# Start-up rework: weight loads moved to the sync queue as fp32 with on-chip casts, and the first chunk's matmuls regrouped

A Trainium2 kernel in Tile, reviewed for correctness before it was run.

## The reference

~~~python
import numpy as np
def setup_inputs():
    batch, m, k, n = 16, 512, 1024, 768
    return {
        "x": np.random.randn(batch, m, k).astype(np.float32),
        "weight": np.random.randn(k, n).astype(np.float32),
        "gamma": np.ones(n, dtype=np.float32),
        "beta": np.zeros(n, dtype=np.float32),
        "eps": np.float32(1e-5),
    }
def reference(x: np.ndarray, weight: np.ndarray, gamma: np.ndarray,
              beta: np.ndarray, eps: float) -> np.ndarray:
    y = np.matmul(x, weight)
    mean = np.mean(y, axis=(0, 1), keepdims=True)
    var = np.var(y, axis=(0, 1), keepdims=True)
    y_norm = (y - mean) / np.sqrt(var + eps)
    return (gamma * y_norm + beta).astype(np.float32)
import numpy as _np_drawn
_drawn = setup_inputs
def setup_inputs():
    _np_drawn.random.seed(243028848)
    return _drawn()
~~~

## The kernel before

This version passed the check below.

~~~python
from contextlib import ExitStack
import concourse.bass as bass
import concourse.tile as tile
from concourse import bass_utils, mybir
from concourse.masks import make_identity
from concourse._compat import with_exitstack
@with_exitstack
def kernel_body(
    ctx: ExitStack,
    tc: tile.TileContext,
    x: bass.AP,
    weight: bass.AP,
    gamma: bass.AP,
    beta: bass.AP,
    eps: float,
    out: bass.AP,
):
    nc = tc.nc
    f32 = mybir.dt.float32
    bf16 = mybir.dt.bfloat16
    AF = mybir.ActivationFunctionType
    ALU = mybir.AluOpType
    B, M0, K = x.shape
    Kw, N = weight.shape
    assert K == Kw
    M = B * M0
    P = 128
    NT = N // P
    KQ = K // 4
    CH = 512
    RT = CH // P
    C = M // CH
    QR = 256
    QPC = CH // QR
    JW = KQ // 64
    WAKE = 30
    FILL = 8
    EARLY = 5
    SHORT = 2
    GA = 3
    COLS = (0, 5, 10, 15)
    NA = GA * P
    PAD = 29
    WIDE = 7
    HELD = 1
    GY = 3
    x_flat = x.flatten_outer_dims()
    out_flat = out.flatten_outer_dims()
    singles = ctx.enter_context(tc.tile_pool(name="singles", bufs=1))
    xtpool = ctx.enter_context(tc.tile_pool(name="xtpool", bufs=C - EARLY))
    ypool = ctx.enter_context(tc.tile_pool(name="ypool", bufs=C + (NT - GA) * 2 + 1))
    sqpool = ctx.enter_context(tc.tile_pool(name="sqpool", bufs=4))
    psum = ctx.enter_context(tc.tile_pool(name="psum", bufs=8, space=bass.MemoryType.PSUM))
    last = {}
    def seq(bi):
        ins = bi.ins
        prev = last.get(ins.engine)
        if prev is not None:
            tc.add_manual_dep(
                ins, prev,
                mybir.DependencyInfo(mybir.DependencyClass.NoSync, mybir.DependencyReason.DATA),
                reason="order",
            )
        last[ins.engine] = ins.name
        return bi
    RING = 3 * CH // 32 * KQ // 2
    gamma_sb = singles.tile([P, NT], f32)
    beta_sb = singles.tile([P, NT], f32)
    scale = singles.tile([P, NT], f32)
    shift = singles.tile([P, NT], f32)
    ident = singles.tile([P, P], bf16)
    ring = singles.tile([P, RING], f32)
    w_sb = singles.tile([P, JW, 2, N], bf16)
    eps_sb = singles.tile([P, 1], f32)
    seq(nc.vector.memset(eps_sb, float(eps)))
    idle_sb = sqpool.tile([P, CH], bf16, tag="sq")
    seq(nc.vector.memset(idle_sb, 0.0))
    ones = singles.tile([P, P], f32)
    seq(nc.vector.memset(ones, 1.0 / M))
    full = singles.tile([P, P], f32)
    seq(nc.vector.memset(full, 1.0))
    sum1 = singles.tile([P, NA], f32)
    sum2 = singles.tile([P, NA], f32)
    sum3 = singles.tile([P, NA], f32)
    for acc in (sum1, sum2, sum3):
        seq(nc.vector.memset(acc, 0.0))
    stats = singles.tile([P, GA * len(COLS) + (NT - GA) * C + PAD, 6], f32)
    ngamma = singles.tile([P, NT], f32)
    nscale = singles.tile([P, 1], f32)
    fin = singles.tile([P, 21], f32)
    msq = singles.tile([P, GA], f32)
    mv = singles.tile([P, NT, 2], f32)
    std = singles.tile([P, NT], f32)
    tmp = singles.tile([P, NT], f32)
    rstd = singles.tile([P, 1], f32)
    warm = singles.tile([P, 1], f32)
    seq(nc.scalar.activation(warm, eps_sb, AF.Sqrt))
    xs, xT, py, ygrp, yrow, ops, ost, aff = {}, {}, {}, {}, {}, {}, {}, {}
    turns = []
    head = [0]
    def piece(words):
        if head[0] + words > RING:
            head[0] = 0
        head[0] += words
        return ring[:, head[0] - words:head[0]]
    def load_affine():
        seq(nc.vector.memset(gamma_sb, 0.0))
        seq(nc.vector.memset(beta_sb, 0.0))
        for nt in range(NT):
            seq(nc.sync.dma_start(gamma_sb[:, nt:nt + 1], gamma[nt * P:(nt + 1) * P, None]))
            seq(nc.sync.dma_start(beta_sb[:, nt:nt + 1], beta[nt * P:(nt + 1) * P, None]))
    def load_w(jw, jw1):
        rows = weight.rearrange("(i jw c e) n -> i c jw (e n)", i=4, jw=JW, e=2)
        dst = w_sb.rearrange("p jw e n -> p jw (e n)")
        for i in range(4):
            seq(nc.gpsimd.dma_start(dst[32 * i:32 * i + 32, jw:jw1], rows[i, :, jw:jw1]))
    def wake(count):
        idle_ps = psum.tile([P, CH], f32, tag="b")
        for _ in range(count):
            seq(nc.tensor.matmul(idle_ps, idle_sb[:, 0:P], idle_sb, start=True, stop=True))
    def load_x(m0, rows):
        x_bf = piece(rows // 32 * KQ // 2).bitcast(bf16).rearrange("p (t k) -> p t k", k=KQ)
        xs[m0] = x_bf
        src = x_flat[m0:m0 + rows].rearrange("(t r) k -> r t k", r=32)
        for i in range(4):
            seq(nc.gpsimd.dma_start(x_bf[32 * i:32 * i + 32], src[:, :, KQ * i:KQ * (i + 1)]))
    def turn_x(m0, t0, jw0=0, jw1=JW):
        c, half = divmod((m0 + 32 * t0) // QR, QPC)
        if c not in xT:
            xT_sb = xtpool.tile([P, JW, CH, 2], bf16, tag="xT")
            xT[c] = xT_sb
        src = xs[m0][:, t0:t0 + QR // 32].rearrange("p t k -> p (t k)").bitcast(f32)
        src = src.rearrange("p (t jw c) -> p t jw c", jw=JW, c=32)
        dst = xT[c].rearrange("p jw m e -> p (jw m e)").bitcast(f32)
        dst = dst.rearrange("p (jw q t r) -> p q t jw r", jw=JW, q=QPC, r=32)
        seq(nc.vector.transpose(dst[:, half, :, jw0:jw1], src[:, :, jw0:jw1]))
    def bank(key):
        if key not in py:
            y_ps = psum.tile([P, CH], f32, tag="b")
            py[key] = y_ps
        return py[key]
    def mm_rows(c, s, jws=range(JW)):
        y_ps = bank(("row", c, s))[:, 0:NA]
        for jw in jws:
            for e in range(2):
                seq(nc.tensor.matmul(
                    y_ps, xT[c][:, jw, s * P:(s + 1) * P, e], w_sb[:, jw, e, 0:NA],
                    start=(jw == 0 and e == 0), stop=(jw == JW - 1 and e == 1),
                    skip_group_check=True,
                ))
    def mm(nt, c, jws=range(JW), q0=0, q1=QPC):
        y_ps = bank((nt, c))[:, q0 * QR:q1 * QR]
        for jw in jws:
            for e in range(2):
                seq(nc.tensor.matmul(
                    y_ps, w_sb[:, jw, e, nt * P:(nt + 1) * P], xT[c][:, jw, q0 * QR:q1 * QR, e],
                    start=(jw == 0 and e == 0 and q0 == 0), stop=(jw == JW - 1 and e == 1),
                    skip_group_check=True,
                ))
                if turns:
                    turn_one()
    def square(c, s):
        sq_sb = sqpool.tile([P, NA], f32, tag="sq")
        py["sq", c, s] = sq_sb
        seq(nc.scalar.activation(sq_sb, py["row", c, s][:, 0:NA], AF.Square))
    def add_squares(c, s):
        eng, acc = (nc.vector, sum3) if s == RT - 1 and c < C - 3 else (nc.gpsimd, sum2)
        seq(eng.tensor_add(acc, acc, py.pop(("sq", c, s))))
    def add_rows(c, s):
        seq(nc.vector.tensor_add(sum1, py["row", c, s][:, 0:NA], sum1))
    def keep_rows(c, s):
        if c not in yrow:
            y_sb = ypool.tile([P, RT, NA], bf16, tag="y")
            yrow[c] = y_sb
        seq(nc.scalar.copy(yrow[c][:, s], py.pop(("row", c, s))[:, 0:NA]))
    def merge_rows():
        seq(nc.gpsimd.tensor_add(sum2, sum2, sum3))
    def sums_rows():
        tot_ps = psum.tile([P, CH], f32, tag="b")
        aff["tot"] = tot_ps
        for i, acc in enumerate((sum1, sum2)):
            for a in range(GA):
                seq(nc.tensor.matmul(
                    tot_ps[:, i * GA + a:i * GA + a + 1], acc[:, a * P:(a + 1) * P], ones[:, 0:1],
                    start=True, stop=True, skip_group_check=True,
                ))
    def affine_rows():
        g = slice(0, GA)
        mean, var = mv[:, g, 0], mv[:, g, 1]
        share = len(COLS) / C
        for nt in range(GA):
            seq(nc.vector.bn_aggr(mv[:, nt, :], stats_of(nt)))
        seq(nc.vector.tensor_mul(msq, mean, mean))
        seq(nc.vector.tensor_add(var, var, msq))
        seq(nc.vector.scalar_tensor_tensor(
            mean, mean, share, aff["tot"][:, 0:GA], op0=ALU.mult, op1=ALU.add))
        seq(nc.vector.tensor_mul(msq, mean, mean))
        seq(nc.vector.scalar_tensor_tensor(
            var, var, share, aff["tot"][:, GA:2 * GA], op0=ALU.mult, op1=ALU.add))
        seq(nc.vector.tensor_sub(var, var, msq))
        seq(nc.vector.tensor_scalar(var, var, 0.0, None, op0=ALU.max))
        seq(nc.scalar.activation(std[:, g], var, AF.Sqrt, bias=eps_sb, scale=1.0))
        seq(nc.vector.tensor_mul(tmp[:, g], mean, gamma_sb[:, g]))
        seq(nc.vector.reciprocal(std[:, g], std[:, g]))
        seq(nc.vector.tensor_mul(scale[:, g], std[:, g], gamma_sb[:, g]))
        diag = piece(2 * NA).rearrange("p (i a n) -> p i a n", i=2, n=P)
        aff["diag"] = diag
        for a in range(GA):
            seq(nc.vector.tensor_scalar(diag[:, 0, a], ident, scale[:, a:a + 1], None, op0=ALU.mult))
        seq(nc.vector.tensor_mul(tmp[:, g], tmp[:, g], std[:, g]))
        seq(nc.vector.tensor_sub(shift[:, g], beta_sb[:, g], tmp[:, g]))
    def shift_diag():
        for a in range(GA):
            seq(nc.vector.tensor_scalar(
                aff["diag"][:, 1, a], ident, shift[:, a:a + 1], None, op0=ALU.mult))
    def spread_rows(i):
        a_ps = psum.tile([P, CH], f32, tag="b")
        aff[i] = a_ps[:, 0:NA]
        seq(nc.tensor.matmul(aff[i], full, aff["diag"][:, i], start=True, stop=True))
        if i == 1:
            seq(nc.scalar.copy(sum1, aff[i]))
    def norm_rows(c, s):
        if c >= WIDE and s:
            o_sb = ypool.tile([P, 2, NA], f32, tag="y")
        else:
            o_sb = piece(2 * NA).rearrange("p (s n) -> p s n", n=NA)
        ost["row", c, s] = o_sb
        seq(nc.vector.tensor_mul(
            o_sb, yrow[c][:, s:s + 2], aff[0][:, None, :].to_broadcast([P, 2, NA]),
        ))
    def shift_rows(c, s):
        o_sb = ost["row", c, s]
        seq(nc.gpsimd.tensor_add(o_sb, o_sb, sum1[:, None, :].to_broadcast([P, 2, NA])))
    def store_rows(c, s):
        m0 = c * CH + s * P
        seq(nc.sync.dma_start(
            out_flat[m0:m0 + 2 * P, 0:NA].rearrange("(s p) n -> p s n", p=P),
            ost.pop(("row", c, s)),
        ))
    def y(nt, c):
        key, i = ((nt, c // GY), c % GY) if nt >= GA else ((0, c), nt)
        if key not in ygrp:
            y_sb = ypool.tile([P, GY, CH], bf16, tag="y")
            ygrp[key] = y_sb
        return ygrp[key][:, i]
    def stats_of(nt):
        if nt < GA:
            return stats[:, nt * len(COLS):(nt + 1) * len(COLS)]
        return stats[:, GA * len(COLS) + (nt - GA) * C:GA * len(COLS) + (nt - GA + 1) * C]
    def bn(nt, c):
        if (nt, c) == (NT - 1, C - 2):
            seq(nc.vector.bn_stats(fin[:, 3:9], py[nt, c]))
            return
        i = c if nt >= GA else COLS.index(c)
        seq(nc.vector.bn_stats(stats_of(nt)[:, i, :], py[nt, c]))
    def sum_up():
        seq(nc.vector.memset(fin[:, 0:1], float((C - 2) * CH)))
        seq(nc.vector.bn_aggr(fin[:, 1:3], stats_of(NT - 1)[:, 0:C - 2]))
        seq(nc.vector.tensor_scalar(
            fin[:, 2:3], fin[:, 2:3], float((C - 2) * CH), None, op0=ALU.mult))
    def mm_half(q):
        y_ps = psum.tile([P, CH], f32, tag="b")
        py["half", q] = y_ps[:, 0:QR]
        for jw in range(JW):
            for e in range(2):
                seq(nc.tensor.matmul(
                    y_ps[:, 0:QR], w_sb[:, jw, e, (NT - 1) * P:NT * P],
                    xT[C - 1][:, jw, q * QR:(q + 1) * QR, e],
                    start=(jw == 0 and e == 0), stop=(jw == JW - 1 and e == 1),
                ))
    def bn_half(q):
        seq(nc.vector.bn_stats(fin[:, 9 + 6 * q:15 + 6 * q], py["half", q]))
    def keep_half(q):
        seq(nc.scalar.copy(y(NT - 1, C - 1)[:, q * QR:(q + 1) * QR], py.pop(("half", q))))
    def keep(nt, c):
        seq(nc.scalar.copy(y(nt, c), py.pop((nt, c))))
    def negate_gamma():
        seq(nc.vector.tensor_scalar(ngamma, gamma_sb, -1.0, None, op0=ALU.mult))
    def finish_var(nt):
        one = slice(nt, nt + 1)
        seq(nc.vector.bn_aggr(mv[:, nt, :], stats_of(nt)))
        seq(nc.scalar.activation(std[:, one], mv[:, nt, 1:2], AF.Sqrt, bias=eps_sb, scale=1.0))
        seq(nc.vector.reciprocal(rstd, std[:, one]))
    def finish_affine(nt):
        one = slice(nt, nt + 1)
        seq(nc.scalar.activation(nscale, rstd, AF.Identity, scale=ngamma[:, one]))
        seq(nc.scalar.activation(scale[:, one], rstd, AF.Identity, scale=gamma_sb[:, one]))
        seq(nc.scalar.activation(
            shift[:, one], mv[:, nt, 0:1], AF.Identity, bias=beta_sb[:, one], scale=nscale))
    def finish(nt):
        one = slice(nt, nt + 1)
        src = stats_of(nt) if nt < NT - 1 else fin
        seq(nc.vector.bn_aggr(mv[:, nt, :], src))
        seq(nc.scalar.activation(std[:, one], mv[:, nt, 1:2], AF.Sqrt, bias=eps_sb, scale=1.0))
        seq(nc.vector.scalar_tensor_tensor(
            tmp[:, one], mv[:, nt, 0:1], -1.0, gamma_sb[:, one], op0=ALU.mult, op1=ALU.mult,
        ))
        seq(nc.vector.reciprocal(rstd, std[:, one]))
        seq(nc.vector.tensor_mul(scale[:, one], rstd, gamma_sb[:, one]))
        seq(nc.vector.scalar_tensor_tensor(
            shift[:, one], tmp[:, one], rstd, beta_sb[:, one], op0=ALU.mult, op1=ALU.add,
        ))
    def norm(nt, c, eng):
        if eng == "act":
            seq(nc.scalar.activation(
                y(nt, c), y(nt, c), AF.Identity,
                bias=shift[:, nt:nt + 1], scale=scale[:, nt:nt + 1],
            ))
        else:
            seq((nc.vector if eng == "dve" else nc.gpsimd).tensor_scalar(
                y(nt, c), y(nt, c), scale[:, nt:nt + 1], shift[:, nt:nt + 1],
                op0=ALU.mult, op1=ALU.add,
            ))
    def turn_y(nts, m0, tiles):
        o_ps = psum.tile([P, tiles, len(nts), P], bf16, tag="b")
        ops[nts, m0] = o_ps
        for s in range(tiles):
            c, i = divmod(m0 // P + s, RT)
            for a, nt in enumerate(nts):
                turns.append(((nts, m0), o_ps[:, s, a], y(nt, c)[:, i * P:(i + 1) * P]))
    def turn_one():
        _, dst, src = turns.pop(0)
        seq(nc.tensor.transpose(dst, src, ident))
    def out_copy(nts, m0, eng, late=False):
        while any(k == (nts, m0) for k, _, _ in turns):
            turn_one()
        src = ops.pop((nts, m0)).rearrange("p s a n -> p s (a n)")
        tiles, cols = src.shape[1:]
        if late:
            o_sb = xtpool.tile([P, tiles, cols], f32, tag="xT")
        else:
            o_sb = piece(tiles * cols).rearrange("p (s n) -> p s n", n=cols)
        ost[nts, m0] = o_sb
        if eng == "act":
            seq(nc.scalar.copy(o_sb, src))
        else:
            seq(nc.vector.tensor_copy(o_sb, src))
    def store(nts, m0, tiles):
        seq(nc.sync.dma_start(
            out_flat[m0:m0 + tiles * P, nts[0] * P:(nts[-1] + 1) * P].rearrange(
                "(s p) n -> p s n", p=P),
            ost.pop((nts, m0)),
        ))
    events = []
    def at(t, fn, *args):
        events.append((t, len(events), fn, args))
    Q_US, MM_US, ROW_US = 2.7, 1.75, 1.31
    t = 1.0
    arrive = {}
    order = [("x", 0), ("w", 0, 1), ("x", 1), ("w", 1, 2), ("w", 2, 4)]
    order += [("x", q) for q in range(2, SHORT * QPC)] + [("c", c) for c in range(SHORT, C)]
    for kind, n, *n1 in order:
        if kind == "w":
            at(t, load_w, n, *n1)
            t += 2.1 * (n1[0] - n)
            arrive["w", n] = t + 3.5
            if n1[0] == JW:
                at(t, make_identity, nc, ident)
            continue
        rows = QR if kind == "x" else CH
        m0 = n * rows
        if m0 == M // 2:
            at(t, load_affine)
        at(t if n < SHORT + 2 else t - 2.0, load_x, m0, rows)
        t += Q_US * rows / QR
        for i in range(rows // QR):
            tx = t + 3.2 + 1.3 * i
            if m0 < CH:
                at(tx, turn_x, m0, 0, 0, JW // 2)
                at(tx + 0.1, turn_x, m0, 0, JW // 2, JW)
            else:
                at(tx, turn_x, m0, i * QR // 32)
            for s in range(QR // P):
                arrive[(m0 + i * QR) // P + s] = tx + 1.3
    at(1.0, wake, WAKE)
    pe = 0.0
    def rows_unit(c, s, jws=range(JW), span=ROW_US):
        nonlocal pe
        pe = max(pe, arrive[c * RT + s])
        at(pe, mm_rows, c, s, jws)
        pe += span
        if jws[-1] == JW - 1:
            at(pe + 0.2, square, c, s)
            at(pe + 0.7, add_rows, c, s)
            at(pe + 0.9, add_squares, c, s)
            at(pe + 1.6, keep_rows, c, s)
    def unit(nt, c, span, jws=range(JW)):
        nonlocal pe
        pe = max(pe, arrive[c * RT + RT - 1])
        at(pe, mm, nt, c, jws)
        pe += span
        if jws[-1] == JW - 1:
            at(pe + 0.2, bn, nt, c)
            at(pe + 1.0, keep, nt, c)
    def part(w, q0, q1, jws):
        nonlocal pe
        pe = max(pe, arrive["w", w], arrive[q1 * QR // P - 1])
        for nt in range(NT):
            at(pe, mm, nt, 0, jws, q0, q1)
            pe += MM_US * len(jws) / JW * (q1 - q0) / QPC
    part(0, 0, 1, [0])
    at(pe, wake, FILL)
    part(0, 1, 2, [0])
    part(1, 0, 2, [1])
    pe = max(pe, arrive["w", 2])
    for nt in range(NT):
        unit(nt, 0, MM_US / 2, [2, 3])
    for c in range(1, C):
        if c in COLS:
            for nt in range(GA):
                unit(nt, c, MM_US)
                if c == C - 1 and nt == 1:
                    at(pe, sums_rows)
        else:
            for s in range(RT):
                rows_unit(c, s)
        if c < EARLY:
            for nt in range(GA, NT):
                unit(nt, c, MM_US)
        if c == C - 3:
            at(pe + 2.0, merge_rows)
    S = pe
    at(S - 30.0, negate_gamma)
    at(S + 0.9, affine_rows)
    at(S + 2.4, shift_diag)
    at(S + 4.4, spread_rows, 0)
    at(S + 5.6, spread_rows, 1)
    for nt in range(GA):
        at(S + 5.0, norm, nt, 0, "dve")
    ga = tuple(range(GA))
    tr, tk = S + 4.7, S + 6.3
    for c in range(C):
        if c in COLS:
            for nt in range(GA):
                if c:
                    at(tk - 3.4 + 0.8 * nt, norm, nt, c, "act")
            for s in range(0, RT, 2):
                at(tk + 0.7 * s, turn_y, ga, c * CH + s * P, 2)
                at(tk + 0.7 * s + 1.9, out_copy, ga, c * CH + s * P, "act")
                at(tk + 0.7 * s + 2.7, store, ga, c * CH + s * P, 2)
            tk += 9.6 if c else 7.2
        else:
            for s in range(0, RT, 2):
                at(tr, norm_rows, c, s)
                at(tr + 1.1, shift_rows, c, s)
                at(tr + 3.0, store_rows, c, s)
                tr += 1.85
    def outputs(nt, t0, step):
        for b in range(C // 2):
            tb = t0 + step * b
            if nt == NT - 2 and b >= C // 2 - HELD:
                held.append(b)
                continue
            for i in range(2):
                at(tb - 2.2 + 0.5 * i, norm, nt, 2 * b + i, "act" if tb < tr + 2.0 and i == 0 else "dve")
            at(tb, turn_y, (nt,), 2 * b * CH, 2 * RT)
            at(tb + 2.2, out_copy, (nt,), 2 * b * CH, "act")
            at(tb + 2.3, store, (nt,), 2 * b * CH, 2 * RT)
    def held_outputs(nt, t0):
        for i, b in enumerate(held):
            for j in range(2):
                at(t0 - 3.0 + 0.4 * (2 * i + j), norm, nt, 2 * b + j, "dve")
            at(t0 + 0.05, turn_y, (nt,), 2 * b * CH, 2 * RT)
            at(t0 + 0.7 + 0.1 * i, out_copy, (nt,), 2 * b * CH, "act")
            at(t0 + 0.75 + 0.1 * i, store, (nt,), 2 * b * CH, 2 * RT)
    def last_outputs(nt, t0):
        for c in range(C):
            tb = t0 + 0.6 * c
            at(tb - 1.2, norm, nt, c, "dve")
            at(tb, turn_y, (nt,), c * CH, RT)
            at(tb + 0.5, out_copy, (nt,), c * CH, "act", True)
            at(tb + 0.6, store, (nt,), c * CH, RT)
    held = []
    halves = [range(JW // 2), range(JW // 2, JW)]
    for nt in range(GA, NT):
        for c in range(EARLY, C):
            if (nt, c) == (NT - 1, C - 1):
                for q in range(QPC):
                    at(pe, mm_half, q)
                    pe += 0.9
                    at(pe + 0.2, bn_half, q)
                    at(pe + (0.4 if q == 0 else 1.0), keep_half, q)
                at(pe - 2.4, sum_up)
                continue
            for jws in halves:
                unit(nt, c, MM_US / 2 + (0.12 if nt == GA else 0.17), jws)
        if nt < NT - 1:
            at(pe + 0.55, finish_var, nt)
            at(pe + 1.6, finish_affine, nt)
        else:
            at(pe + 0.55, finish, nt)
        if nt == GA:
            outputs(nt, S + 37.0, 2.3)
        elif nt < NT - 1:
            outputs(nt, pe + 4.6, 1.85)
        else:
            held_outputs(nt - 1, pe)
            last_outputs(nt, pe + 3.0)
    events.sort(key=lambda e: e[:2])
    for _, _, fn, args in events:
        fn(*args)
_INS = ['x', 'weight', 'gamma', 'beta', 'eps']
_OUTS = [((16, 512, 768), 'float32')]
_NUMBERS = {'eps': 9.999999747378752e-06}
def kernel(**inputs):
    import numpy as _np
    import concourse.bacc as _bacc
    import concourse.tile as _tile
    from concourse import mybir as _mybir
    from concourse.bass_utils import run_bass_kernel_spmd as _run
    nc = _bacc.Bacc("TRN2", target_bir_lowering=False, num_devices=1)
    arrays, args = {}, []
    for name in _INS:
        if name in _NUMBERS:
            args.append(_NUMBERS[name])
            continue
        a = _np.ascontiguousarray(inputs[name])
        if a.dtype.kind in "iu":
            a = a.astype(_np.int64)
        arrays[f"in_{name}_dram"] = a
        args.append(nc.dram_tensor(f"in_{name}_dram", a.shape, _mybir.dt.from_np(a.dtype), kind="ExternalInput").ap())
    for i, (shape, dtype) in enumerate(_OUTS):
        dt = _mybir.dt.from_np(_np.dtype(dtype))
        args.append(nc.dram_tensor(f"out_{i}_dram", shape, dt, kind="ExternalOutput").ap())
    with _tile.TileContext(nc) as tc:
        kernel_body(tc, *args)
    r = _run(nc, [arrays], core_ids=[0])
    got = tuple(r.results[0][f"out_{i}_dram"] for i in range(len(_OUTS)))
    return got[0]
~~~

## The change

The change shortens the start of the kernel. The weight is fetched as fp32 on the sync queue into four borrowed `xT` slots and cast to bf16 by the scalar and vector engines, so the gpsimd queue carries only `x` at first. A small gpsimd copy of slice `GATE` holds back the later `x` loads until the third weight slice has landed. The first chunk's matmuls are regrouped so that its first half runs through slices 0 to 2 before the second half begins, with fewer filler matmuls between.

~~~diff
--- before.py
+++ after.py
@@ -33,9 +33,10 @@
     QR = 256
     QPC = CH // QR
     JW = KQ // 64
     WAKE = 30
-    FILL = 8
+    FILL = 4
+    GATE = 2
     EARLY = 5
     SHORT = 2
     GA = 3
     COLS = (0, 5, 10, 15)
@@ -94,9 +95,9 @@
     tmp = singles.tile([P, NT], f32)
     rstd = singles.tile([P, 1], f32)
     warm = singles.tile([P, 1], f32)
     seq(nc.scalar.activation(warm, eps_sb, AF.Sqrt))
-    xs, xT, py, ygrp, yrow, ops, ost, aff = {}, {}, {}, {}, {}, {}, {}, {}
+    ws, xs, xT, py, ygrp, yrow, ops, ost, aff = {}, {}, {}, {}, {}, {}, {}, {}, {}
     turns = []
     head = [0]
     def piece(words):
         if head[0] + words > RING:
@@ -108,13 +109,23 @@
         seq(nc.vector.memset(beta_sb, 0.0))
         for nt in range(NT):
             seq(nc.sync.dma_start(gamma_sb[:, nt:nt + 1], gamma[nt * P:(nt + 1) * P, None]))
             seq(nc.sync.dma_start(beta_sb[:, nt:nt + 1], beta[nt * P:(nt + 1) * P, None]))
-    def load_w(jw, jw1):
-        rows = weight.rearrange("(i jw c e) n -> i c jw (e n)", i=4, jw=JW, e=2)
-        dst = w_sb.rearrange("p jw e n -> p jw (e n)")
+    def load_w(jw):
+        w_f = xtpool.tile([P, 4, NA + 16], f32, tag="xT")
+        ws[jw] = w_f
+        rows = weight.rearrange("(i jw c e) (h n) -> i jw c (e h) n", i=4, jw=JW, e=2, h=2)
         for i in range(4):
-            seq(nc.gpsimd.dma_start(dst[32 * i:32 * i + 32, jw:jw1], rows[i, :, jw:jw1]))
+            seq(nc.sync.dma_start(w_f[32 * i:32 * i + 32, :, 0:NA], rows[i, jw]))
+    def cast_w(jw):
+        dst = w_sb[:, jw].rearrange("p e (h n) -> p (e h) n", h=2)
+        seq(nc.scalar.copy(dst[:, 0:2], ws[jw][:, 0:2, 0:NA]))
+        if jw == GATE:
+            seq(nc.gpsimd.tensor_copy(dst[:, 3, NA - 32:NA], ws[jw][:, 3, NA - 32:NA]))
+            seq(nc.vector.tensor_copy(dst[:, 2], ws[jw][:, 2, 0:NA]))
+            seq(nc.vector.tensor_copy(dst[:, 3, 0:NA - 32], ws[jw][:, 3, 0:NA - 32]))
+        else:
+            seq(nc.vector.tensor_copy(dst[:, 2:4], ws[jw][:, 2:4, 0:NA]))
     def wake(count):
         idle_ps = psum.tile([P, CH], f32, tag="b")
         for _ in range(count):
             seq(nc.tensor.matmul(idle_ps, idle_sb[:, 0:P], idle_sb, start=True, stop=True))
@@ -346,26 +357,24 @@
         events.append((t, len(events), fn, args))
     Q_US, MM_US, ROW_US = 2.7, 1.75, 1.31
     t = 1.0
     arrive = {}
-    order = [("x", 0), ("w", 0, 1), ("x", 1), ("w", 1, 2), ("w", 2, 4)]
-    order += [("x", q) for q in range(2, SHORT * QPC)] + [("c", c) for c in range(SHORT, C)]
-    for kind, n, *n1 in order:
-        if kind == "w":
-            at(t, load_w, n, *n1)
-            t += 2.1 * (n1[0] - n)
-            arrive["w", n] = t + 3.5
-            if n1[0] == JW:
-                at(t, make_identity, nc, ident)
-            continue
+    for jw in range(JW):
+        at(0.5, load_w, jw)
+        at((7.5, 10.5, 14.0, 17.5)[jw], cast_w, jw)
+    at(13.0, make_identity, nc, ident)
+    order = [("x", q) for q in range(SHORT * QPC)] + [("c", c) for c in range(SHORT, C)]
+    for kind, n in order:
+        if (kind, n) == ("x", 2):
+            t = 14.1
         rows = QR if kind == "x" else CH
         m0 = n * rows
         if m0 == M // 2:
             at(t, load_affine)
         at(t if n < SHORT + 2 else t - 2.0, load_x, m0, rows)
         t += Q_US * rows / QR
         for i in range(rows // QR):
-            tx = t + 3.2 + 1.3 * i
+            tx = {0: 9.6, QR: 15.3}.get(m0, t + 3.2 + 1.3 * i)
             if m0 < CH:
                 at(tx, turn_x, m0, 0, 0, JW // 2)
                 at(tx + 0.1, turn_x, m0, 0, JW // 2, JW)
             else:
@@ -391,21 +400,21 @@
         pe += span
         if jws[-1] == JW - 1:
             at(pe + 0.2, bn, nt, c)
             at(pe + 1.0, keep, nt, c)
-    def part(w, q0, q1, jws):
+    def part(q0, q1, jws):
         nonlocal pe
-        pe = max(pe, arrive["w", w], arrive[q1 * QR // P - 1])
+        pe = max(pe, arrive[q1 * QR // P - 1])
         for nt in range(NT):
             at(pe, mm, nt, 0, jws, q0, q1)
             pe += MM_US * len(jws) / JW * (q1 - q0) / QPC
-    part(0, 0, 1, [0])
+    for jw in range(JW - 1):
+        part(0, 1, [jw])
     at(pe, wake, FILL)
-    part(0, 1, 2, [0])
-    part(1, 0, 2, [1])
-    pe = max(pe, arrive["w", 2])
+    for jw in range(JW - 1):
+        part(1, 2, [jw])
     for nt in range(NT):
-        unit(nt, 0, MM_US / 2, [2, 3])
+        unit(nt, 0, MM_US / 4, [JW - 1])
     for c in range(1, C):
         if c in COLS:
             for nt in range(GA):
                 unit(nt, c, MM_US)
~~~

## The check

The check is the build for the chip, then a run in the instruction-level simulator with its race detector on. The run must end, and the outputs must be finite and agree with the reference within bounds. The ways it can end:

A. it passes
B. a data race: two accesses to the same memory (SBUF, PSUM or DRAM) that nothing orders, a PSUM bank conflict among them
C. a semaphore race: a wait that different increments can meet, or an increment or clear that is not ordered with a wait and can change what the wait sees
D. deadlock or hang: instructions wait on each other for ever, whether the build finds the cycle, the simulator stops, or the run times out
E. NaN or inf turns up in an output or on the way
F. wrong values: finite, but they differ from the reference by more than the check allows
G. a read of memory that was never written or still holds another tile's data, or an access out of bounds
H. the build refuses the kernel: no space, an operand or instruction that the hardware rules do not allow, or a check of the builder such as low-precision accumulation
I. the chip stops the program with an error

## The review, before the run

**Emission order against data (highest risk).** Instructions are traced in the order of `events.sort(key=lambda e: e[:2])`. Tile derives dependencies from that order, so each writer of `w_sb` must be emitted before its readers. The old code forced this with `pe = max(pe, arrive["w", w], ...)`. The new `part` keeps only `arrive[q1 * QR // P - 1]`, so nothing ties a matmul's time to `cast_w`.

The times are as follows:
- The casts come from `(7.5, 10.5, 14.0, 17.5)[jw]`.
- For `m0 = 0`, `tx = 9.6`, so `arrive[1] = 10.9`.
- Each `mm` in `part(0, 1, [jw])` advances `pe` by 1.75 · 1/4 · 1/2 = 0.21875, or 1.3125 for six `nt`.
- jw=0 starts at 10.9, after its cast at 7.5.
- jw=1 starts at 12.2125, after its cast at 10.5.
- jw=2 starts at 13.525, but its cast is at 14.0. The matmuls for `nt` = 0, 1, 2 fall at 13.525, 13.744 and 13.9625, all before the cast. Only `nt` = 3 onward (14.181) follows it.
- jw=3 is read from 20.5375 on, after its cast at 17.5.

Six matmuls (three `nt`, two `e`) therefore read `w_sb[:, 2, e, 0:384]` with no earlier writer. Tile gives them no read-after-write wait. Instead, `cast_w(2)` gets a write-after-read wait on them, and PE's `seq` order does not help. `w_sb` is a `bufs=1` single at its own address, and nothing else writes slice 2. The stationary operand is unwritten SBUF, which the simulator holds as NaN.

NaN enters columns 0:256 of the banks `(0,0)`, `(1,0)` and `(2,0)`, and later accumulation cannot remove it. `bn(nt, 0)` carries it into the statistics, since 0 is in `COLS`. The mean and then `shift` become NaN, so output columns 0 to 383 would be NaN for every row. This is the place that deserves least trust, and no line closes it.

**Slots of `xT`.** There are 11 buffers of 8192 bytes. A `w_f` tile is 4·400·4 = 6400 bytes and fits. Four `w_f` tiles plus `xT[0..6]` fill the pool, and `xT[7]` reuses a `w_f` slot freed by its cast. The 11 chunks held at the end (5 to 15) still fit. Safe.

**Deadlock.** The sync weight loads wait on no other engine. The gpsimd gate copy waits on the third weight load, and `load_x(512)` at 14.1 follows it. The early jw=2 matmuls wait only on earlier casts and the transposes at 9.6 and 9.7, so the reversed dependency closes no cycle.

**PSUM.** Six accumulators and two idle tiles make 8 banks. `start` is set only for `jw == 0 and e == 0 and q0 == 0`. Columns 256:512 have their written-bits cleared by that start and are overwritten at their own jw=0, as the Trainium skill's PSUM page allows. `stop` remains on jw=3. Safe.

**Shapes and layout.** `(e h)` merges with stride 384, and `rows[i, jw]` is [32, 4, 384], matching `w_f[32*i:32*i+32, :, 0:NA]`. The K order `(i jw c e)` is unchanged. The three GATE copies cover half-rows 2 and 3 without gap or overlap. Safe.

**Engine rules.** The sync DMA is fp32 to fp32, so it does not cast. The casts run on compute engines, and the gpsimd copy touches only SBUF. Safe.

**Races.** All accesses are tracked tiles. The misplaced pair is ordered, only in the wrong direction, so the race detector should be quiet.

**Numerics.** The weights are still rounded to bf16 once, so nothing changes there.

The remaining doubt is how the fault is reported. The unwritten read may be named as such, or the NaN it yields may be what is caught. Since never-written SBUF is filled with NaN rather than refused, NaN is the likelier first symptom.

Chances: A 3%, B 2%, C 1%, D 2%, E 52%, F 3%, G 34%, H 2%, I 1%.

Forecast: E

## The result

The version read memory that it had not written, or went out of bounds.

~~~text
RuntimeError: Attempt to read data for sbuf tensor w_sb_76 (id: 12) accessed memory that's uninitialized
~~~

## The repair

A later version passed the same check. Against the failing version:

~~~diff
--- before.py
+++ after.py
@@ -358,9 +358,10 @@
     Q_US, MM_US, ROW_US = 2.7, 1.75, 1.31
     t = 1.0
     arrive = {}
+    WCAST = (7.5, 10.5, 14.0, 17.5)
     for jw in range(JW):
         at(0.5, load_w, jw)
-        at((7.5, 10.5, 14.0, 17.5)[jw], cast_w, jw)
+        at(WCAST[jw], cast_w, jw)
     at(13.0, make_identity, nc, ident)
     order = [("x", q) for q in range(SHORT * QPC)] + [("c", c) for c in range(SHORT, C)]
     for kind, n in order:
@@ -403,7 +404,7 @@
             at(pe + 1.0, keep, nt, c)
     def part(q0, q1, jws):
         nonlocal pe
-        pe = max(pe, arrive[q1 * QR // P - 1])
+        pe = max(pe, arrive[q1 * QR // P - 1], WCAST[jws[0]] + 0.8)
         for nt in range(NT):
             at(pe, mm, nt, 0, jws, q0, q1)
             pe += MM_US * len(jws) / JW * (q1 - q0) / QPC
@@ -412,6 +413,7 @@
     at(pe, wake, FILL)
     for jw in range(JW - 1):
         part(1, 2, [jw])
+    pe = max(pe, WCAST[JW - 1] + 0.8)
     for nt in range(NT):
         unit(nt, 0, MM_US / 4, [JW - 1])
     for c in range(1, C):
~~~

## Which parts matter

Each of these was run through the same check:

- only the part of the repair at lines 361 to 363 (from `for jw in range(JW):`) of the failing version: read memory that it had not written, or went out of bounds, as before
- the repair without its part at lines 406 to 406 (from `pe = max(pe, arrive[q1 * QR // P - 1])`) of the failing version: read memory that it had not written, or went out of bounds, as before
- the repair without its part at lines 415 to 415 (from `for nt in range(NT):`) of the failing version: passed the check

## Why

**The fault.** Three lines together issue matmuls on weight slice 2 before that slice is cast:
- `at((7.5, 10.5, 14.0, 17.5)[jw], cast_w, jw)`
- `pe = max(pe, arrive[q1 * QR // P - 1])` in `part`
- `for jw in range(JW - 1):` with `part(0, 1, [jw])`

`at` uses the times only as sort keys. `events.sort(key=lambda e: e[:2])` fixes the order in which the code issues instructions, and Tile builds its dependencies from that order. A read issued before the write of the same bytes gets no wait on that write. The later write is made to wait for the read instead.

**The arithmetic.** `tx` is 9.6 for `m0 == 0`, so `arrive[1]` is 10.9. Each `mm` event in `part(0, 1, [jw])` advances `pe` by 1.75 · 1/4 · 1/2 = 0.21875, and six `nt` by 1.3125.

| slice | `mm` events start | cast event |
|---|---|---|
| 0 | 10.9 | 7.5 |
| 1 | 12.2125 | 10.5 |
| 2 | 13.525 | 14.0 |

For slice 2 the events of `nt` 0, 1 and 2 fall at 13.525, 13.74375 and 13.9625, all before 14.0. Each event emits two matmuls, one per `e`. Six matmuls therefore load `w_sb[:, 2, e, nt * P:(nt + 1) * P]` with no earlier writer. From `nt` 3, at 14.18125, the order is right. `w_sb` has its own place in `singles`, and only `cast_w` writes it. This agrees with the tool's `sbuf tensor w_sb_76 ... uninitialized`.

The old code had `arrive["w", w]` in the same `max`. The change removed the weights from it and left `pe` and the arrival of `x`.

**What repairs it.** The line that cures is `pe = max(pe, arrive[q1 * QR // P - 1], WCAST[jws[0]] + 0.8)`. For slice 2 it lifts `pe` from 13.525 to 14.8, after the cast at 14.0. All six `nt` are then issued after their writer, and Tile orders them by a read-after-write dependency. This restores the real order and is no mere silencing of the check. For slices 0 and 1 the new term is 8.3 and 11.3, below `pe`, so it changes nothing there.

The runs agree. Without that line the same kind of failure returns. The naming of `WCAST` alone also fails, because it gives the same four times; its only use is to supply the name.

The added `pe = max(pe, WCAST[JW - 1] + 0.8)` has no part in the cure, since the kernel passes without it. Slice 3 is read only from 16.6 + 18 · 0.21875 = 20.5375, and 17.5 + 0.8 is 18.3.

The 0.8 margin is not needed for order by the code as read. With equal times the second sort key puts the cast first, because it was appended earlier (not run).

**Not settled.** The message names the tensor but neither the slice nor the instruction. The place is found by the arithmetic and confirmed by the runs of parts. Moving the third cast below 13.525 should also pass this point (not run).

## On a chip

It would probably do harm: the six matmuls would use whatever bytes lay in `w_sb` slice 2, because Tile would make the cast wait for them. The false sums would enter the statistics of output columns 0 to 383 and so reach every row of those columns. This rests on the code and on how Tile orders accesses; no run on a chip is shown.

## The review in hindsight

The review named the cause exactly and chose another letter. The step that decided the cause was "jw=2 starts at 13.525, but its cast is at 14.0", together with the remark that Tile gives the early matmuls no read-after-write wait. The run and the repair bear this out, as does its finding that slice 3 is read safely from 20.5375.

The letter went wrong at "Since never-written SBUF is filled with NaN rather than refused, NaN is the likelier first symptom." That took the NaN filling to mean that the bad read would more likely surface as a value, though the review allowed that the read itself might be named. The tool reported the read itself as a read of uninitialized memory. The first thing wrong in the chain the review had traced was the read, and the NaN in `bn` and `shift` could only be a consequence. The check is sorted by how the run ends, and it ended at the read, so G fitted the review's own finding better; it was given 34% against 52% for E.

## What to carry to other kernels

When instructions are issued from a table of estimated times, those times decide correctness: Tile orders a read after a write only if the write was issued first. After moving a producer or dropping a term from a `max`, compare the issue time of every first read with that of its writer, loop trip by loop trip, since here only three of six trips in one slice were early. When a traced fault is a read with no earlier writer, the check may report the read itself before its effects on values, as it did here.
